# A change to a kernel

A Trainium2 kernel in Tile for eight cores. Each change is traced through the code before it is run; then its result is given, and at the end why.

## The inputs

From the reference program:

~~~python
D_MODEL = 2048
BATCH = 1
SEQ = 512
DEPTH = 1
D_MIX = D_MODEL
D_LRU = D_MIX // 2
D_RWKV = D_MIX - D_LRU
LRU_HEADS = 4
LRU_HEAD_DIM = D_LRU // LRU_HEADS
CONV_WIDTH = 4
LRU_C = 8.0
RWKV_HEAD_DIM = 64
RWKV_HEADS = D_RWKV // RWKV_HEAD_DIM
W_LORA = 64
A_LORA = 64
G_LORA = 160
RWKV_PROJ_W = 3 * D_RWKV + W_LORA + A_LORA + G_LORA
IN_W = 2 * D_LRU + RWKV_PROJ_W
D_FF = -(-8 * D_MODEL // (3 * 256)) * 256
N_MOD = 6
RMS_EPS = 1e-6
GN_EPS = 64e-5
L2_EPS = 1e-12
kernel_name = "hybrid_rglru_rwkv7_adaln_layer"
_IN_SPLITS = [D_LRU, 2 * D_LRU]
_RWKV_SPLITS = [int(s) for s in np.cumsum([D_RWKV, D_RWKV, D_RWKV, W_LORA, A_LORA])]
_first_inputs = setup_float32
~~~

The reference program's inputs, by name, type and shape, before any split over the cores:

~~~text
x: bfloat16 [1, 512, 2048]
c: bfloat16 [1, 2048]
w_ada: bfloat16 [1, 2048, 12288]
b_ada: bfloat16 [1, 12288]
norm_mix_g: bfloat16 [1, 2048]
w_in: bfloat16 [1, 2048, 5408]
conv_w: bfloat16 [1, 4, 1024]
conv_b: bfloat16 [1, 1024]
lru_wa: bfloat16 [1, 4, 256, 256]
lru_ba: bfloat16 [1, 1024]
lru_wx: bfloat16 [1, 4, 256, 256]
lru_bx: bfloat16 [1, 1024]
lru_lambda: bfloat16 [1, 1024]
rwkv_mu: bfloat16 [1, 3360]
rwkv_w0: bfloat16 [1, 1024]
rwkv_w2: bfloat16 [1, 64, 1024]
rwkv_a0: bfloat16 [1, 1024]
rwkv_a2: bfloat16 [1, 64, 1024]
rwkv_g2: bfloat16 [1, 160, 1024]
rwkv_k_k: bfloat16 [1, 1024]
rwkv_k_a: bfloat16 [1, 1024]
rwkv_r_k: bfloat16 [1, 16, 64]
rwkv_ln_g: bfloat16 [1, 1024]
rwkv_ln_b: bfloat16 [1, 1024]
w_out: bfloat16 [1, 2048, 2048]
norm_ffn_g: bfloat16 [1, 2048]
w_gu: bfloat16 [1, 2048, 11264]
w_down: bfloat16 [1, 5632, 2048]
final_norm_g: bfloat16 [2048]
~~~

## The kernel

This version passes the check below. Parts that the changes do not touch are left out, as marked.

~~~python
import concourse.bass as bass
from concourse import mybir
BF = mybir.dt.bfloat16
F32 = mybir.dt.float32
ACT = mybir.ActivationFunctionType
OP = mybir.AluOpType
AX = mybir.AxisListType
R8 = ("core_a", "core_b", "hbm")
GRP = [list(range(8))]
P = 128
T = 512
EXPM = -0.6065306597126334
K = 1024
def input_shard_spec():
    row = (None, R8)
    return {
        "norm_mix_g": row, "norm_ffn_g": row, "final_norm_g": (R8,),
        "conv_b": row, "lru_ba": row, "lru_bx": row, "lru_lambda": row,
        "rwkv_w0": row, "rwkv_a0": row, "rwkv_k_k": row, "rwkv_k_a": row,
        "rwkv_ln_g": row, "rwkv_ln_b": row,
        "conv_w": (None, None, R8), "rwkv_r_k": (None, R8, None),
        "rwkv_w2": (None, None, R8), "rwkv_a2": (None, None, R8), "rwkv_g2": (None, None, R8),
# ... lines 23 to 26 left out
def bc(ap, shape):
    return ap.broadcast_to(shape)
def kernel(tc, ins, outs):
    nc = tc.nc
    v, s, g, pe, sy = nc.vector, nc.scalar, nc.gpsimd, nc.tensor, nc.sync
# ... lines 32 to 36 left out
    ):
        EN = mybir.EngineType
# ... lines 39 to 41 left out
        def B(i, shape=None, dt=F32):
            cnt[0] += 1
            return psp.tile(shape or [P, 512], dt, name=f"b{i}_{cnt[0]}", offset=i * 2 * K)
        def L(shape, dt, name, off):
            return big.tile(shape, dt, name=name, offset=int(off * K))
# ... lines 47 to 53 left out
        wlo = L([P, 16, 288], BF, "wlo", 64.5)
# ... lines 55 to 59 left out
        ya = L([P, 8, T], BF, "ya", 94)
        yb = L([P, 8, T], BF, "yb", 102)
        u_all = L([P, 8, T], BF, "u_all", 110)
        wout = L([P, 16, 256], BF, "wout", 118)
        lo_all = L([P, 3, 8, 64], BF, "lo_all", 126)
        idf = cst.tile([P, P], F32, name="idf")
        idb = cst.tile([P, P], BF, name="idb")
        nidb = cst.tile([P, P], BF, name="nidb")
        bdb = cst.tile([P, P], BF, name="bdb")
        cent = cst.tile([P, P], BF, name="cent")
        bd64 = cst.tile([P, P], BF, name="bd64")
        onb = cst.tile([P, P], BF, name="onb")
        onf = cst.tile([P, P], F32, name="onf")
        mk2 = cst.tile([P, 2, P], BF, name="mk2")
        mkn = cst.tile([P, P], BF, name="mkn")
        v.memset(onf[:], 1.0)
        v.memset(onb[:], 1.0)
        g.affine_select(out=idf[:], in_=onf[:], pattern=[[1, P]], compare_op=OP.is_equal, fill=0.0, base=0, channel_multiplier=-1)
        for i, cmp in enumerate((OP.is_gt, OP.is_ge)):
            g.affine_select(out=mk2[:, i], in_=onb[:], pattern=[[1, P]], compare_op=cmp, fill=0.0, base=0, channel_multiplier=-1)
        g.affine_select(out=mkn[:], in_=onb[:], pattern=[[-1, P]], compare_op=OP.is_gt, fill=0.0, base=0, channel_multiplier=1)
        pid = nc.partition_id()
        DEP = mybir.DependencyInfo(mybir.DependencyClass.Sync, mybir.DependencyReason.DATA)
        iname = lambda i: getattr(i, "ins", i).name
        raw = lambda i: getattr(i, "ins", i)
        lds = []
        def ld(dst, src, after=(), depth=3):
            i = sy.dma_start(out=dst, in_=src)
            for a_ in after:
                tc.add_manual_dep(raw(i), iname(a_), DEP, reason="order")
            if len(lds) >= depth:
                tc.add_manual_dep(raw(i), iname(lds[-depth]), DEP, reason="throttle")
            lds.append(i)
            return i
        def ldt(dst, src, **kw):
            return sy.dma_start(out=dst, in_=src)
        tokt = cst.tile([1, 16], F32, name="tokt")
        ntok = [0]
        def token():
            i = g.memset(tokt[:, ntok[0]:ntok[0] + 1], 0.0)
            ntok[0] += 1
            return i
        cT = cst.tile([P, 16], BF, name="cT")
        sy.dma_start(out=cT[:], in_=ins["c"][0].rearrange("(p k) -> p k", k=16))
        nrow = cst.tile([4, P], BF, name="nrow")
        s.dma_start(out=nrow[0:2], in_=ins["norm_mix_g"][0].rearrange("(t p) -> t p", p=P))
        s.dma_start(out=nrow[2:4], in_=ins["norm_ffn_g"][0].rearrange("(t p) -> t p", p=P))
        sy.dma_start(out=xo[:], in_=ins["x"][0][ds(pid * 64, 64)])
        wada = ins["w_ada"][0].rearrange("(p k) (m c) -> p k m c", k=16, m=6)
        for m in range(2):
            sy.dma_start(out=wam[:, :, m], in_=wada[:, :, m, ds(pid * 256, 256)])
        brow = cst.tile([6, 256], BF, name="brow")
        sy.dma_start(out=brow[:], in_=ins["b_ada"][0].rearrange("(m c) -> m c", m=6)[:, ds(pid * 256, 256)])
        xin = ins["x"][0].rearrange("(a p) f -> p a f", p=P)
        row2 = cst.tile([14, P], BF, name="row2")
        mu_in = ins["rwkv_mu"]
        g.dma_start(out=row2[0:3], in_=mu_in[0, 0:3072].rearrange("(a x) -> a x", a=3)[:, ds(pid * P, P)])
        g.dma_start(out=row2[3:5], in_=mu_in[0, 3072:3328].rearrange("(a x) -> a x", a=2))
        g.dma_start(out=row2[5:6], in_=mu_in[0:1, 3232:3360])
        for i, n in enumerate(("rwkv_k_k", "rwkv_k_a", "rwkv_w0", "rwkv_a0")):
            g.dma_start(out=row2[6 + i:7 + i], in_=ins[n][0:1])
        g.dma_start(out=row2[10:14], in_=ins["conv_w"][0])
        win = ins["w_in"][0].rearrange("(k p) c -> p k c", p=P)
        def wload(w_, o_, after=(), n=2):
            e_ = 16 // n
            for q in range(n):
                ld(w_[:, q * e_:(q + 1) * e_], win[:, q * e_:(q + 1) * e_, ds(pid * P + o_, P)], after)
        w2p = cst.tile([P, P], BF, name="w2p")
        a2p = cst.tile([P, P], BF, name="a2p")
        g2a = cst.tile([P, P], BF, name="g2a")
        g2b = cst.tile([P, P], BF, name="g2b")
        row3 = cst.tile([7, P], BF, name="row3")
        wa_ = cst.tile([P, 2, P], BF, name="wa_")
        wx_ = cst.tile([P, 2, P], BF, name="wx_")
        xown = cst.tile([P, 4, 256], BF, name="xown")
        fgb = cst.tile([P, 256], BF, name="fgb")
        gfb = cst.tile([P, 256], BF, name="gfb_b")
# ... lines 137 to 146 left out
        mAK = cst.tile([P, 2, 64], BF, name="mAK")
        mAB = cst.tile([P, 2, 64], BF, name="mAB")
        mPN = cst.tile([P, 64], BF, name="mPN")
        id2 = cst.tile([P, 64], BF, name="id2")
        for a in range(2):
            h_ = slice(64 * a, 64 * a + 64)
            v.tensor_copy(mAK[h_], mk2[h_, :, h_])
            v.tensor_scalar(mAB[h_], mk2[h_, :, h_], -1.0, None, OP.mult)
# ... lines 155 to 157 left out
        gne = cst.tile([P, 1], F32, name="gne")
        rme = cst.tile([P, 1], F32, name="rme")
        v.memset(gne[:], 64e-5)
        v.memset(rme[:], 1e-6)
        nhf = cst.tile([P, 1], F32, name="nhf")
        v.memset(nhf[:], -0.5)
        gsa = cst.tile([P, 8, 2, 2], F32, name="gsa")
        shfa = cst.tile([P, 8, 2], BF, name="shfa")
        lo_s = cst.tile([P, 3, 64], BF, name="lo_s")
        cc1 = tc.collective(replica_groups=GRP, shared_outs=[xnA[:], gsa[:], lo_all[:], u_all[:]], sems=9)
        cc = cc1.__enter__()
        sem = list(cc.sems)
        def bcast(cx, dst, src, pat, sm):
            inc = cx.remote_dma_broadcast_einops(dst, src, remote_sem=sm, repeat=pat)
            cx.wait_inc(sm, inc, acquire=[dst])
        cs = cst.tile([P, 16], BF, name="cs")
        s.activation(cs[:], cT[:], ACT.Silu)
        s.preload_act_table_set("sigmoid_and_others")
        ssq = cst.tile([64, 2], F32, name="ssq")
        rsx = cst.tile([64, 1], F32, name="rsx")
# ... lines 178 to 186 left out
        v.tensor_copy(xs[:, 0:8], pxt[:, 0:8])
        s.copy(xs[:, 8:16], pxt[:, 8:16])
        xinc = [cc.remote_dma_broadcast_einops(xnA[:, :, 0:8], xs[:, 0:8], remote_sem=sem[5], repeat="R p k t -> S p R k t")]
        pr1 = B(6)
# ... lines 191 to 193 left out
        col1 = cst.tile([P, 16], F32, name="col1")
# ... lines 195 to 203 left out
        mod4 = cst.tile([P, 2, 2], F32, name="mod4")
        v.tensor_tensor(mod4[:], pa[:, 0:4].rearrange("p (m t) -> p m t", m=2), bada[:, 0:2], OP.add)
        gs = cst.tile([P, 2, 2], F32, name="gs")
        v.scalar_tensor_tensor(gs[:, 0], mod4[:, 1], 1.0, gmx, OP.add, OP.mult)
        v.tensor_copy(gs[:, 1], mod4[:, 0])
        ginc = cc.remote_dma_broadcast_einops(gsa[:], gs[:], remote_sem=sem[0], repeat="R p m t -> S p R m t")
        xinc.append(cc.remote_dma_broadcast_einops(xnA[:, :, 8:16], xs[:, 8:16], remote_sem=sem[8], repeat="R p k t -> S p R k t"))
        t0 = token()
        cc.wait_inc(sem[5], xinc[0], acquire=[xnA[:, :, 0:8]])
        cc.wait_inc(sem[0], ginc, acquire=[gsa[:]])
        cc.wait_inc(sem[8], xinc[1], acquire=[xnA[:, :, 8:16]])
        for q in range(2):
            ld(wlo[:, 8 * q:8 * q + 8], win[:, 8 * q:8 * q + 8, 5120:5408], (t0,))
        wload(wk, 3072)
        ldt(w2p[0:64], ins["rwkv_w2"][0])
        ldt(a2p[64:128], ins["rwkv_a2"][0], depth=4)
        for k in range(16):
            G_ = gsa[:, k // 2, 0, k % 2:k % 2 + 1]
            S_ = gsa[:, k // 2, 1, k % 2:k % 2 + 1]
            o_ = hT[:, k, 2:514].rearrange("p (r t) -> p r t", r=8)
            if k % 3 < 2:
                v.tensor_scalar(o_, xnA[:, :, k], G_, S_, OP.mult, OP.add)
            else:
                s.activation(o_, xnA[:, :, k], ACT.Identity, bias=S_, scale=G_)
        wa2 = L([P, 16, 4, 256], BF, "wa2", 0)
        rec_cm = tc.sbuf_pool(name="rec", bufs=1)
        rec = rec_cm.__enter__()
        def h1(n):
            return rec.tile([P, T], BF, tag="h1", bufs=10, name=n)
        def R_(shape, dt, n):
            return rec.tile(shape, dt, name=n)
        def l2(n):
            return rec.tile([P, T], F32, tag="l2", bufs=5, name=n)
        prf = cst.tile([P, 24], F32, name="prf")
# ... lines 238 to 240 left out
        omu = cst.tile([P, 6], F32, name="omu")
        v.tensor_scalar(omu[:], prf[:, 0:6], -1.0, 1.0, OP.mult, OP.add)
        ka1 = cst.tile([P, 1], F32, name="ka1")
        v.tensor_scalar(ka1[:], prf[:, 7:8], -1.0, 1.0, OP.mult, OP.add)
        def pc(i):
            return prf[:, i:i + 1]
        MU, KK, KA, W0, A0, CW, CB, BA, BX, LAM, LNG, LNB, RKP = 0, 6, 7, 8, 9, 10, 14, 15, 16, 17, 18, 19, 20
        def proj(w_, p_, ks):
            for k in ks:
                pe.matmul(p_[:], lhsT=w_[:, k], rhs=hT[:, k, 2:514], start=k == 0, stop=k == 15)
        def mix(src, i, out, tmp):
            s.activation(tmp[:], src[:], ACT.Identity, scale=omu[:, i:i + 1])
            v.tensor_copy(out[:, 0:1], tmp[:, 0:1])
            v.scalar_tensor_tensor(out[:, 1:T], src[:, 0:T - 1], pc(MU + i), tmp[:, 1:T], OP.mult, OP.add)
# ... lines 255 to 264 left out
        v.tensor_copy(hown[:], hT[:, :, ds(pid * 64 + 1, 65)])
        def warm(n, bank, rhs):
            pdm = B(bank)
            for _ in range(n):
                pe.matmul(pdm[:], lhsT=onb[:], rhs=rhs, start=True, stop=True)
# ... lines 270 to 272 left out
        for i, o_ in enumerate((0, 128, 160)):
# ... lines 274 to 287 left out
        fq = []
        def fill(n):
            for _ in range(n):
                if fq:
                    fq.pop(0)()
        def bg(w_, p_):
            for k in range(16):
                fq.append(lambda k=k: proj(w_, p_, (k,)))
# ... lines 296 to 350 left out
        def low(n):
            return tc.high_priority(offset=-n)
        vm = R_([P, T], BF, "vm")
        pv, pgt, pr = B(5), B(7), B(6)
# ... lines 355 to 365 left out
        hb = cst.tile([P, 2], F32, name="hb")
# ... lines 367 to 369 left out
        AK = R_([P, 2, 2, 4, 64], BF, "AK")
        def rot(n):
            return rec.tile([P, 2, 4, 64], BF, tag=n, bufs=2, name=n)
        def tsl(c):
            return slice(c * 64, c * 64 + 64)
# ... lines 375 to 378 left out
        PN, PT0 = rot("PN"), R_([P, 2, 4, 64], BF, "PT0")
        def pair(dst, w, lf, rf):
            for j in range(4):
                for a in range(2):
                    c = 2 * j + a
                    for h in range(2):
                        pe.matmul(dst[hsl[a], h, w * 256 + j * 64:w * 256 + j * 64 + 64], lhsT=lf(h, c), rhs=rf(h, c), start=True, stop=True)
# ... lines 386 to 395 left out
        def behind(i, j):
            tc.add_manual_dep(raw(i), iname(j), DEP, reason="order")
# ... lines 398 to 402 left out
        rkb = cst.tile([P, P], BF, name="rkb")
        g.tensor_scalar(rkb[:], bdb[:], pc(RKP), None, OP.mult)
        g.tensor_scalar(gl[:], gT[:], pc(LNG), 0.0, OP.mult, OP.add)
        def conv():
            behind(v.tensor_scalar(uf[:], plru[:], pc(CW + 3), pc(CB), OP.mult, OP.add), i_tt)
            for k in range(3):
                d = 3 - k
                v.scalar_tensor_tensor(uf[:, d:T], plru[:, 0:T - d], pc(CW + k), uf[:, d:T], OP.mult, OP.add)
# ... lines 411 to 413 left out
        RA = R_([P, 4, 2, 2, 64], BF, "RA")
        fill(6)
        pTT = B(2, [P, 512])
        pe.matmul(pTT[:], lhsT=idb[:], rhs=TTb[:].rearrange("p h j t -> p (h j t)"), start=True, stop=True, skip_group_check=True)
        PT = PT0
        for st in range(1, 6):
            pPn = B(4)
            pPt = B(3) if st < 5 else None
            for h in range(2):
                for j in range(4):
                    o_ = slice((h * 4 + j) * 64, (h * 4 + j) * 64 + 64)
                    for a in range(2):
                        pe.matmul(pPn[hsl[a], o_], lhsT=PT[hsl[a], h, j], rhs=PN[hsl[a], h, j], start=True, stop=True)
            if pPt is not None:
                for h in range(2):
                    for j in range(4):
                        o_ = slice((h * 4 + j) * 64, (h * 4 + j) * 64 + 64)
                        for a in range(2):
                            pe.matmul(pPt[hsl[a], o_], lhsT=PN[hsl[a], h, j], rhs=PT[hsl[a], h, j], start=True, stop=True)
            fill((5, 5, 6, 6, 5)[st - 1])
            nPN = rot("PN")
            v.tensor_copy(nPN[:].rearrange("p h j t -> p (h j t)"), pPn[:])
            PN = nPN
            if pPt is not None:
                nPT = rot("PT")
                s.copy(nPT[:].rearrange("p h j t -> p (h j t)"), pPt[:])
                PT = nPT
            for h in range(2):
                for j in range(4):
                    o_ = slice((h * 4 + j) * 64, (h * 4 + j) * 64 + 64)
                    for a in range(2):
                        pe.matmul(pTT[hsl[a], o_], lhsT=PN[hsl[a], h, j], rhs=TTb[hsl[a], h, j], start=False, stop=True,
                                  skip_group_check=True)
            if st == 5:
                mix(pr, 0, rm, mixB)
                v.tensor_tensor(ar[:, 1], c8(rm), E3p[:, :, 1:65], OP.mult)
                g.tensor_tensor(rk[:], rm[:], kp[:], OP.mult)
            TTb = rot("TTb")
            s.copy(TTb[:].rearrange("p h j t -> p (h j t)"), pTT[:])
            if st == 1:
                v.tensor_tensor(AK[:, 0], pp4(pAK0, 0), m4(mAK[:, 0]), OP.mult)
                pbt = B(1)
# ... lines 456 to 461 left out
                uinc = cc.remote_dma_broadcast_einops(u_all[:], ub[:], remote_sem=sem[2], repeat="R p t -> S p R t")
                tu_ = token()
            if st == 2:
                mix(pv, 2, vm, mixA)
                pbt = B(0)
                for j in range(4):
                    pe.matmul(pbt[:, j * P:(j + 1) * P], lhsT=bh[:, j * P:(j + 1) * P], rhs=nidb[:], start=True, stop=True)
                s.copy(btok[:].rearrange("p j x -> p (j x)"), pbt[:])
                lt = cst.tile([P, 8], F32, name="lt")
                v.tensor_scalar(lt[:, 0:1], pc(LAM), -1.0, pc(LAM), OP.mult, OP.max)
# ... lines 472 to 484 left out
                v.tensor_scalar(lt[:, 6:7], lt[:, 6:7], -4.0, None, OP.mult)
            if st == 3:
                pbt = B(1)
                for j in range(4):
                    pe.matmul(pbt[:, j * P:(j + 1) * P], lhsT=vm[:, j * P:(j + 1) * P], rhs=cent[:], start=True, stop=True)
                s.copy(vt[:].rearrange("p j x -> p (j x)"), pbt[:])
                pbt = B(0)
                for j in range(4):
                    pe.matmul(pbt[:, j * P:(j + 1) * P], lhsT=kh[:, j * P:(j + 1) * P], rhs=idb[:], start=True, stop=True)
                s.copy(ktok[:].rearrange("p j x -> p (j x)"), pbt[:])
            if st == 4:
                pak = B(0)
                for j in range(4):
                    for h in range(2):
                        o_ = slice((j * 2 + h) * 64, (j * 2 + h) * 64 + 64)
                        for a in range(2):
                            pe.matmul(pak[hsl[a], o_], lhsT=AK[hsl[a], 0, h, j], rhs=vt[hsl[a], j, h * 64:h * 64 + 64], start=True, stop=True)
                v.tensor_copy(RA[:, :, :, 1], pak[:].rearrange("p (j h x) -> p j h x", j=4, h=2))
        wo_in = ins["w_out"][0].rearrange("(k p) c -> p k c", p=P)
        ld(wout[:, 0:8], wo_in[:, 0:8], (tu_,))
        for m in range(3):
            for q in range(2):
                ld(wa2[:, 8 * q:8 * q + 8, m], wada[:, 8 * q:8 * q + 8, 2 + m, ds(pid * 256, 256)])
        ld(xown[:], xin[:, :, ds(pid * 256, 256)])
        ld(wout[:, 8:16], wo_in[:, 8:16])
        ldt(fgb[:], ins["final_norm_g"].rearrange("(o f) -> o f", o=1).broadcast_to([P, 256]), depth=4)
        ldt(gfb[:], ins["b_ada"][0:1, ds(pid * 256 + 5 * 2048, 256)].broadcast_to([P, 256]), depth=4)
        pP1 = B(5, [P, 2, 512])
        pair(pP1, 0, f_bh, f_rr)
        pair(pP1, 1, f_kh, f_rr)
        wguA = L([P, 16, 4, P], BF, "wguA", 32)
        guin = ins["w_gu"][0].rearrange("(k p) c -> p k c", p=P)
        def gload(dst, o_, n, after=(), depth=4):
            for q in range(2):
                src = guin[:, 8 * q:8 * q + 8, ds(pid * 704 + o_, n)]
                ld(dst[:, 8 * q:8 * q + 8], src if n <= P else src.rearrange("p k (m c) -> p k m c", c=P), after, depth)
        UP = 5632
        gload(wguA[:, :, 0:2], 0, 256, (), 3)
        pX = B(3, [P, 4, 2, 128])
        Xb = R_([P, 4, 2, 2, 64], BF, "Xb")
        for j in range(4):
            for h in range(2):
                for a in range(2):
                    pe.matmul(pX[hsl[a], j, h], lhsT=TTb[hsl[a], h, j], rhs=RA[hsl[a], j, h].rearrange("p w x -> p (w x)"),
                              start=True, stop=True)
        for gi in range(2):
            (s.copy if gi == 0 else v.tensor_copy)(
                Xb[:, 2 * gi:2 * gi + 2].rearrange("p j h w x -> p j h (w x)"), pX[:, 2 * gi:2 * gi + 2])
        v.tensor_tensor(AB1[:], pp4(pP1, 0), m4(mAB[:, 1]), OP.mult)
        v.tensor_tensor(AK[:, 1], pp4(pP1, 1), m4(mAK[:, 1]), OP.mult)
        s.preload_act_table_set("gelu_apprx_tanh_and_others")
        fill(5)
        pMN = B(0, [P, 2, 2, 4, 64])
        MT = R_([P, 4, 2, 64], BF, "MT")
        ND = R_([P, 4, 2, 64], F32, "ND")
        RT = R_([P, 4, 2, 64], BF, "RT")
        for j in range(4):
            for h in range(2):
                for a in range(2):
                    W_, XV = Xb[hsl[a], j, h, 0], Xb[hsl[a], j, h, 1]
                    bk, kk_ = btok[hsl[a], j, hsl[h]], ktok[hsl[a], j, hsl[h]]
                    vv = vt[hsl[a], j, hsl[h]]
                    pe.matmul(pMN[hsl[h], a, 0, j], lhsT=W_, rhs=bk, start=True, stop=True)
                    pe.matmul(pMN[hsl[h], a, 1, j], lhsT=bk, rhs=XV, start=True, stop=False)
                    pe.matmul(pMN[hsl[h], a, 1, j], lhsT=kk_, rhs=vv, start=False, stop=True)
        pRT = B(5, [P, 2, 512])
        for j in range(4):
# ... lines 552 to 554 left out
        cc.wait_inc(sem[2], uinc, acquire=[u_all[:]])
        up = R_([P, 2, T], BF, "up")
        v.tensor_copy(up[:], u_all[:, ds((pid // 2) * 2, 2)])
        pgr, pgi = B(4), B(3)
        for p_, w_ in ((pgr, wa_), (pgi, wx_)):
            for k in range(2):
                pe.matmul(p_[:], lhsT=w_[:, k], rhs=up[:, k], start=k == 0, stop=k == 1)
        ge = h1("ge")
        rg, ig, aa, m2 = l2("rg"), l2("ig"), l2("aa"), l2("m2")
        fill(6)
        e4 = eG[:].rearrange("p (j a) -> p a j", a=2)
        ja = lambda t_: t_[:].rearrange("p j a x -> p a j x")
        s.copy(ja(MT), pMN[:, :, 0])
        v.tensor_tensor(ja(RT), pRT[:, :, 0:256].rearrange("p a (j t) -> p a j t", j=4),
                        ar[:, 1].rearrange("p (j a) t -> p a j t", a=2), OP.add)
        v.tensor_tensor(ja(ND), pMN[:, :, 1], bc(e4.unsqueeze(3), [P, 2, 4, 64]), OP.mult)
        def lru1():
            s.activation(rg[:], pgr[:], ACT.Tanh, bias=hb[:, 0:1], scale=0.5)
            s.activation(ig[:], pgi[:], ACT.Tanh, bias=hb[:, 1:2], scale=0.5)
            s.activation(ge[:], pgt[:], ACT.Gelu_apprx_tanh)
            s.preload_act_table_set("natural_log_exp_and_others")
            s.activation(m2[:], rg[:], ACT.Exp, scale=lt[:, 7:8], bias=lt[:, 7:8])
            s.activation(aa[:], rg[:], ACT.Exp, scale=lt[:, 6:7], bias=lt[:, 6:7])
            g.tensor_scalar(ig[:], ig[:], 1.0, 0.5, OP.add, OP.mult)
            v.tensor_scalar(m2[:], m2[:], 1.0, -1e-38, OP.subtract, OP.min)
            g.tensor_tensor(ig[:], ig[:], uf[:], OP.mult)
            s.activation(m2[:], m2[:], ACT.Ln, scale=-1.0)
            s.activation(m2[:], m2[:], ACT.Exp, scale=0.5)
            v.memset(m2[:, 0:1], 1.0)
        ysq = h1("ysq")
        rs = R_([P, T], F32, "rs")
        t1 = R_([P, T], F32, "t1")
        ybo = R_([P, T], BF, "ybo")
        yao = R_([P, T], BF, "yao")
        bvg = R_([P, T], F32, "bvg")
        pY = B(0, [P, 2, 512])
        fsc = cst.tile([P, 1], F32, name="fsc")
        def ylocal(j):
            js = slice(j * 64, j * 64 + 64)
            for h in range(2):
                for a in range(2):
                    pe.matmul(pY[hsl[h], a, js], lhsT=vt[hsl[a], j, hsl[h]], rhs=AK[hsl[a], 1, h, j],
                              start=j == 0, stop=False, skip_group_check=True)
                    pe.matmul(pY[hsl[h], a, js], lhsT=Xb[hsl[a], j, h, 1], rhs=AB1[hsl[a], h, j],
                              start=False, stop=False, skip_group_check=True)
        NDc = ND[:].rearrange("p j a x -> p (j a) x")
        MTc = MT[:].rearrange("p j a x -> p (j a) x")
        RTc = RT[:].rearrange("p j a x -> p (j a) x")
        Sb = rec.tile([P, 64], BF, tag="Sb", bufs=8, name="Sb")
        v.tensor_copy(Sb[:], NDc[:, 0])
        DD = cst.tile([P, 8], F32, name="DD")
        v.tensor_tensor(DD[:, 0:7], eG[:, 0:7], eG[:, 1:8], OP.mult)
        def ft(n):
            return rec.tile([P, 64], F32, tag=n, bufs=2, name=n)
# ... lines 609 to 613 left out
        def ada(m, t):
            for k in range(16):
                pe.matmul(pm[:, m * 2 + t:m * 2 + t + 1], lhsT=wa2[:, k, m, t * P:(t + 1) * P], rhs=cs[:, k:k + 1],
                          start=k == 0, stop=k == 15)
        for c in range(1, 7):
            pS = pSs[:, 64 * c:64 * c + 64]
            ada((c - 1) // 2, (c - 1) % 2)
            if 2 <= c <= 5:
                ylocal(c - 2)
            for h in range(2):
                pe.matmul(pS[hsl[h], 0:64], lhsT=MTc[hsl[h], c], rhs=Sb[hsl[h]], start=True, stop=True)
            Sb = rec.tile([P, 64], BF, tag="Sb", bufs=8, name="Sb")
            Sbs.append(Sb)
# ... lines 627 to 630 left out
            if c < 6:
                qD = ft("qD")
                v.scalar_tensor_tensor(qD[:], pS[:, 0:64], DD[:, c:c + 1], ee[:], OP.mult, OP.add)
            if c == 1:
                lru1()
        assert not fq
        fence = v.tensor_copy(fsc[:], pY[:, 1, 255:256])
        for c in range(1, 8):
            for h in range(2):
                i_ = pe.matmul(pY[hsl[h], c % 2, c // 2 * 64:c // 2 * 64 + 64], lhsT=Sbs[c][hsl[h]], rhs=RTc[hsl[h], c], start=False,
                               stop=True, skip_group_check=True)
                behind(i_, fence)
        cc1.__exit__(None, None, None)
        z_all = L([P, 8, 2, 514], BF, "z_all", 48)
        ssg = cst.tile([8, T], F32, name="ssg")
        cz = tc.collective(replica_groups=GRP, shared_outs=[ya[:], yb[:], shfa[:], z_all[:, :, :, 2:514], ssg[:]], sems=10)
        cc = cz.__enter__()
        sem = list(cc.sems)
        sends = []
        def send(dst, src, pat="R p t -> S p R t"):
            sm = sem[len(sends)]
            sends.append((sm, cc.remote_dma_broadcast_einops(dst, src, remote_sem=sm, repeat=pat), dst))
        def recv(i):
            cc.wait_inc(sends[i][0], sends[i][1], acquire=[sends[i][2]])
        mod6 = cst.tile([P, 3, 2], F32, name="mod6")
        v.tensor_tensor(mod6[:], pm[:, 0:6].rearrange("p (m t) -> p m t", m=3), bada[:, 2:5], OP.add)
        shf = cst.tile([P, 2], BF, name="shf")
        v.tensor_copy(shf[:], mod6[:, 1])
        Gf = cst.tile([P, 2], F32, name="Gf")
        v.scalar_tensor_tensor(Gf[:], mod6[:, 2], 1.0, gfn, OP.add, OP.mult)
        hss = [slice(0, 256), slice(256, 512)]
        pbo = B(5)
        pe.matmul(pbo[:], lhsT=rkb[:], rhs=rk[:], start=True, stop=True)
        pvr = B(2)
        def gna(hf):
            hs = hss[hf]
            yv = pY[:, :, hf * 128:hf * 128 + 128].rearrange("p a (j t) -> p j a t", t=64)
            r4 = lambda t_: t_[:, hs].rearrange("p (j a t) -> p j a t", a=2, t=64)
            s.activation(r4(ysq), yv, ACT.Square)
            pe.matmul(pvr[:, hs], lhsT=bd64[:], rhs=ysq[:, hs], start=True, stop=True)
            s.activation(rs[:, hs], pvr[:, hs], ACT.Ln, bias=gne[:])
            s.activation(rs[:, hs], rs[:, hs], ACT.Exp, scale=-0.5)
            return yv, r4
        def gnb(hf, yv, r4):
            hs = hss[hf]
            v.tensor_tensor(r4(t1), yv, r4(gl), OP.mult)
            v.tensor_tensor(t1[:, hs], t1[:, hs], rs[:, hs], OP.mult)
            v.tensor_tensor(ybo[:, hs], t1[:, hs], bvg[:, hs], OP.add)
        def lru3(hf):
            hs = hss[hf]
            v.tensor_tensor(ig[:, hs], ig[:, hs], m2[:, hs], OP.mult)
            v.tensor_tensor_scan(rg[:, hs], aa[:, hs], ig[:, hs], rg[:, 255:256] if hf else 0.0, OP.mult, OP.add)
            return v.tensor_tensor(yao[:, hs], rg[:, hs], ge[:, hs], OP.mult)
        def bonus(hf, after):
            hs = hss[hf]
            behind(v.tensor_tensor(bvg[:, hs], pbo[:, hs], vm[:, hs], OP.mult), after)
            v.scalar_tensor_tensor(bvg[:, hs], bvg[:, hs], pc(LNB), gT[:, hs], OP.add, OP.mult)
        i_ya = lru3(0)
        y0 = gna(0)
        y1 = gna(1)
        bonus(0, i_ya)
        gnb(0, *y0)
        i_ya = lru3(1)
        bonus(1, i_ya)
        gnb(1, *y1)
        send(shfa[:], shf[:])
        for hf in range(2):
            send(ya[:, :, hss[hf]], yao[:, hss[hf]])
            send(yb[:, :, hss[hf]], ybo[:, hss[hf]])
        for i in range(5):
            recv(i)
        pxo = B(6, [P, 2, 512], BF)
        for t in range(2):
            for q in range(4):
                pe.transpose(pxo[:, t, q * P:(q + 1) * P], xown[:, q, t * P:(t + 1) * P], idb[:])
        xoT = rec.tile([P, 2, 512], BF, name="xoT")
        s.copy(xoT[:], pxo[:])
        warm(5, 4, vm[:])
        def gw(m, k):
            return wguA[:, k, m] if m < 4 else wguB[:, k, m - 4]
        x2T = L([P, 2, T], F32, "x2T", 110)
        zz = L([P, 2, T], BF, "zz", 114)
        sqz = L([P, 2, T], BF, "sqz", 116)
        rsb = L([P, T], F32, "rsb", 126)
        ssl = cst.tile([1, T], F32, name="ssl")
        po = [[B(4), B(7)], [B(3), B(5)]]
        v.tensor_copy(z_all[:, :, :, 1], shfa[:])
        for hf in range(2):
            hs = hss[hf]
            for t in range(2):
                for k in range(8):
                    pe.matmul(po[hf][t][:, 0:256], lhsT=wout[:, k, t * P:(t + 1) * P], rhs=ya[:, k, hs], start=k == 0, stop=False)
            for t in range(2):
                for k in range(8):
                    pe.matmul(po[hf][t][:, 0:256], lhsT=wout[:, 8 + k, t * P:(t + 1) * P], rhs=yb[:, k, hs], start=False, stop=k == 7)
                v.scalar_tensor_tensor(x2T[:, t, hs], po[hf][t][:, 0:256], mod6[:, 0, t:t + 1], xoT[:, t, hs], OP.mult, OP.add)
                s.activation(sqz[:, t, hs], x2T[:, t, hs], ACT.Square)
                v.tensor_scalar(zz[:, t, hs], x2T[:, t, hs], Gf[:, t:t + 1], None, OP.mult)
                if hf == 0:
                    send(z_all[:, :, t, 2:258], zz[:, t, hs])
            if hf == 0:
                zt = token()
            pss = B(6)
            for t in range(2):
                pe.matmul(pss[:, 0:256], lhsT=onb[:], rhs=sqz[:, t, hs], start=t == 0, stop=t == 1)
            s.copy(ssl[0:1, hs], pss[0:1, 0:256])
            if hf:
                send(z_all[:, :, :, 258:514], zz[:, :, hs], "R p t s -> S p R t s")
            send(ssg[0:8, hs], ssl[0:1, hs], "R p t -> S (R p) t")
        for i in range(5, 10):
            recv(i)
        cz.__exit__(None, None, None)
        wguB = L([P, 16, 7, P], BF, "wguB", 64.5)
        gload(wguA[:, :, 2:4], UP, 256, (zt,))
        gload(wguB[:, :, 0, 0:64], 640, 64)
        gload(wguB[:, :, 0, 64:128], UP + 640, 64)
        gload(wguB[:, :, 1:3], 256, 256)
        gload(wguB[:, :, 3:5], UP + 256, 256)
        gload(wguB[:, :, 5], 512, P)
        gload(wguB[:, :, 6], UP + 512, P)
        ld(wa2[:, :, 3], wada[:, :, 5, ds(pid * 256, 256)])
        wd = L([P, 8, 5, 256], BF, "wd", 0)
        wdh = L([P, 4, 256], BF, "wdh", 20)
        x2k = L([P, 4, 256], F32, "x2k", 22)
        wdin = ins["w_down"][0].rearrange("(r q) f -> r q f", r=8)
        wdp = wdin.rearrange("(a b) q f -> b q a f", b=2)
        for b in range(2):
            ld(wdh[64 * b:64 * b + 64], wdp[b, 640:704])
        for r in range(8):
            ld(wd[:, r], wdin[r, 0:640].rearrange("(i p) f -> p i f", p=P))
        rec_cm.__exit__(None, None, None)
        ffn_cm = tc.sbuf_pool(name="ffn", bufs=1)
        ffn = ffn_cm.__enter__()
        act_all = ffn.tile([P, 8, 5, T], BF, name="act_all")
        act_h = ffn.tile([P, 9, T], BF, name="act_h")
        ca = tc.collective(replica_groups=GRP, shared_outs=[act_all[:], act_h[:]], sems=2)
        cc = ca.__enter__()
        sem = list(cc.sems)
        shb = cst.tile([P, 11], F32, name="shb")
        banks = [(7, 4), (6, 2), (3, 5)]
        bi = [0]
        def ftile(dt, n, bufs=2):
            return ffn.tile([P, 256], dt, tag=n, bufs=bufs, name=n)
        def rstd(h2):
            hs2 = slice(h2 * 256, h2 * 256 + 256)
            prs = B(h2)
            pe.matmul(prs[:, 0:256], lhsT=onf[0:8], rhs=ssg[0:8, hs2], start=True, stop=True)
            s.preload_act_table_set("natural_log_exp_and_others")
            s.activation(rsb[:, hs2], prs[:, 0:256], ACT.Ln, scale=1.0 / 2048, bias=rme[:])
            s.activation(rsb[:, hs2], rsb[:, hs2], ACT.Exp, scale=-0.5)
        def gu(m, hf, bk):
            p_ = B(bk)
            r_ = slice(1, 258) if hf == 0 else slice(258, 514)
            n = 257 if hf == 0 else 256
            for n_, k in enumerate([*range(0, 16, 2), *range(1, 16, 2)]):
                pe.matmul(p_[:, 0:n], lhsT=gw(m, k), rhs=z_all[:, k // 2, k % 2, r_], start=n_ == 0, stop=n_ == 15)
            if hf == 0:
                s.copy(shb[:, m:m + 1], p_[:, 0:1])
                return p_[:, 1:257]
            return p_[:, 0:256]
        for hf in range(2):
            hs = slice(hf * 256, hf * 256 + 256)
            inc = 0
            for n_i, i in enumerate((1, 2, 0, 3, 4, 5)):
                bk = banks[bi[0] % 3]
                bi[0] += 1
                n = 64 if i == 0 else P
                if i == 0:
                    pgx = gu(4, hf, bk[0])
                    gp_, up_ = pgx[0:64], pgx[64:128]
                    gb, ub_ = shb[0:64, 4:5], shb[64:128, 4:5]
                else:
                    mg, mu_ = ((0, 2), (1, 3), (5, 7), (6, 8), (9, 10))[i - 1]
                    pg_, pu_ = gu(mg, hf, bk[0]), gu(mu_, hf, bk[1])
                    gp_, up_ = pg_, pu_
                    gb, ub_ = shb[:, mg:mg + 1], shb[:, mu_:mu_ + 1]
                if hf == 0 and n_i == 0:
                    rstd(0)
                if hf == 0 and n_i == 4:
                    rstd(1)
                if hf == 1 and i == 2:
# ... lines 812 to 814 left out
                    gfc = cst.tile([P, 256], F32, name="gfc")
# ... lines 816 to 822 left out
                if i == 0:
# ... lines 824 to 827 left out
                    for b in range(2):
                        inc += cc.remote_dma_broadcast_einops(act_h[64 * b:64 * b + 64, 1 - b:9 - b, hs], ac[0:64],
                                                              remote_sem=sem[hf], repeat="R p t -> S p R t")
                else:
                    v.tensor_tensor(tu[:], up_, rsb[:, hs], OP.mult)
                    v.scalar_tensor_tensor(ac[:], tu[:], ub_, sg[:], OP.add, OP.mult)
# ... lines 834 to 837 left out
        for t in range(2):
            px2 = B(t)
            for q in range(4):
                pe.transpose(px2[:, q * P:(q + 1) * P], x2T[:, t, q * P:(q + 1) * P], idf[:])
            s.copy(x2k[:, :, t * P:(t + 1) * P], px2[:].rearrange("p (q f) -> p q f", q=4))
        x3_all = L([P, 4, 8, 129], F32, "x3_all", 32)
        ots = [L([P, 8, 256], BF, f"ot{q}", 64.5 + 4 * q) for q in range(4)]
        cf = tc.collective(replica_groups=GRP, shared_outs=[x3_all[:]], sems=4)
        cc = cf.__enter__()
        sem = list(cc.sems)
        oin = outs[0][0].rearrange("(q p) f -> p q f", p=P)
        s.preload_act_table_set("natural_log_exp_and_others")
        ms.__exit__(None, None, None)
        ms = tc.manual_schedule(engines={EN.Activation, EN.SP, EN.Pool, EN.PE, EN.DVE})
        ms.__enter__()
        tinc = []
        def finish(q):
            cc.wait_inc(sem[q], tinc[q], acquire=[x3_all[:, q]])
            sr = ffn.tile([P, 1], F32, tag="sr", bufs=2, name="sr")
# ... lines 857 to 867 left out
        for q in range(4):
# ... lines 869 to 877 left out
            x3 = ffn.tile([P, 256], F32, tag="x3", bufs=2, name="x3")
            v.tensor_tensor(x3[:], pd[:, 0:256], gfc[:], OP.mult)
            v.tensor_tensor(x3[:], x3[:], x2k[:, q], OP.add)
            pay = ffn.tile([P, 129], F32, tag="pay", bufs=2, name="pay")
            jk = ffn.tile([P, 256], BF, tag="jk", bufs=2, name="jk")
# ... lines 883 to 892 left out
~~~

## The check

Each version is built for the chip and then run in the instruction-level simulator with its race detector on. The run must end, and the outputs must be finite and agree with the reference within bounds. A version can fail by a data race, a semaphore race, a deadlock, NaN or inf, wrong values, a read of memory that it has not written, or a refusal by the build. The simulator fills memory that was never written with NaN and refuses most reads of bytes that still belong to an earlier tile. Tile gives a tile its slot at its first write; tiles of one tag take their slots in the order in which the code first writes them, while other ready work may be reordered; a deadlock over slots is found when the kernel is built.

## Change 1, to the kernel above

~~~diff
--- before.py
+++ after.py
@@ -108,6 +108,8 @@
         wada = ins["w_ada"][0].rearrange("(p k) (m c) -> p k m c", k=16, m=6)
         for m in range(2):
             sy.dma_start(out=wam[:, :, m], in_=wada[:, :, m, ds(pid * 256, 256)])
+        win = ins["w_in"][0].rearrange("(k p) c -> p k c", p=P)
+        sy.dma_start(out=wlo[:, 0:4], in_=win[:, 0:4, 5120:5408])
         brow = cst.tile([6, 256], BF, name="brow")
         sy.dma_start(out=brow[:], in_=ins["b_ada"][0].rearrange("(m c) -> m c", m=6)[:, ds(pid * 256, 256)])
         xin = ins["x"][0].rearrange("(a p) f -> p a f", p=P)
@@ -212,8 +214,8 @@
         cc.wait_inc(sem[5], xinc[0], acquire=[xnA[:, :, 0:8]])
         cc.wait_inc(sem[0], ginc, acquire=[gsa[:]])
         cc.wait_inc(sem[8], xinc[1], acquire=[xnA[:, :, 8:16]])
-        for q in range(2):
-            ld(wlo[:, 8 * q:8 * q + 8], win[:, 8 * q:8 * q + 8, 5120:5408], (t0,))
+        for a_, b_ in ((4, 10), (10, 16)):
+            ld(wlo[:, a_:b_], win[:, a_:b_, 5120:5408], (t0,))
         wload(wk, 3072)
         ldt(w2p[0:64], ins["rwkv_w2"][0])
         ldt(a2p[64:128], ins["rwkv_a2"][0], depth=4)
@@ -430,7 +432,7 @@
                         o_ = slice((h * 4 + j) * 64, (h * 4 + j) * 64 + 64)
                         for a in range(2):
                             pe.matmul(pPt[hsl[a], o_], lhsT=PN[hsl[a], h, j], rhs=PT[hsl[a], h, j], start=True, stop=True)
-            fill((5, 5, 6, 6, 5)[st - 1])
+            fill((5, 5, 6, 6, 2)[st - 1])
             nPN = rot("PN")
             v.tensor_copy(nPN[:].rearrange("p h j t -> p (h j t)"), pPn[:])
             PN = nPN
@@ -514,12 +516,13 @@
         pair(pP1, 1, f_kh, f_rr)
         wguA = L([P, 16, 4, P], BF, "wguA", 32)
         guin = ins["w_gu"][0].rearrange("(k p) c -> p k c", p=P)
-        def gload(dst, o_, n, after=(), depth=4):
-            for q in range(2):
+        def gload(dst, o_, n, after=(), depth=4, qs=range(2)):
+            for q in qs:
                 src = guin[:, 8 * q:8 * q + 8, ds(pid * 704 + o_, n)]
                 ld(dst[:, 8 * q:8 * q + 8], src if n <= P else src.rearrange("p k (m c) -> p k m c", c=P), after, depth)
         UP = 5632
         gload(wguA[:, :, 0:2], 0, 256, (), 3)
+        gload(wguA[:, :, 2:4], UP, 256, (), 3, (0,))
         pX = B(3, [P, 4, 2, 128])
         Xb = R_([P, 4, 2, 2, 64], BF, "Xb")
         for j in range(4):
@@ -533,7 +536,7 @@
         v.tensor_tensor(AB1[:], pp4(pP1, 0), m4(mAB[:, 1]), OP.mult)
         v.tensor_tensor(AK[:, 1], pp4(pP1, 1), m4(mAK[:, 1]), OP.mult)
         s.preload_act_table_set("gelu_apprx_tanh_and_others")
-        fill(5)
+        fill(3)
         pMN = B(0, [P, 2, 2, 4, 64])
         MT = R_([P, 4, 2, 64], BF, "MT")
         ND = R_([P, 4, 2, 64], F32, "ND")
@@ -561,7 +564,7 @@
                 pe.matmul(p_[:], lhsT=w_[:, k], rhs=up[:, k], start=k == 0, stop=k == 1)
         ge = h1("ge")
         rg, ig, aa, m2 = l2("rg"), l2("ig"), l2("aa"), l2("m2")
-        fill(6)
+        fill(2)
         e4 = eG[:].rearrange("p (j a) -> p a j", a=2)
         ja = lambda t_: t_[:].rearrange("p j a x -> p a j x")
         s.copy(ja(MT), pMN[:, :, 0])
@@ -571,7 +574,6 @@
         def lru1():
             s.activation(rg[:], pgr[:], ACT.Tanh, bias=hb[:, 0:1], scale=0.5)
             s.activation(ig[:], pgi[:], ACT.Tanh, bias=hb[:, 1:2], scale=0.5)
-            s.activation(ge[:], pgt[:], ACT.Gelu_apprx_tanh)
             s.preload_act_table_set("natural_log_exp_and_others")
             s.activation(m2[:], rg[:], ACT.Exp, scale=lt[:, 7:8], bias=lt[:, 7:8])
             s.activation(aa[:], rg[:], ACT.Exp, scale=lt[:, 6:7], bias=lt[:, 6:7])
@@ -581,6 +583,7 @@
             s.activation(m2[:], m2[:], ACT.Ln, scale=-1.0)
             s.activation(m2[:], m2[:], ACT.Exp, scale=0.5)
             v.memset(m2[:, 0:1], 1.0)
+            s.preload_act_table_set("gelu_apprx_tanh_and_others")
         ysq = h1("ysq")
         rs = R_([P, T], F32, "rs")
         t1 = R_([P, T], F32, "t1")
@@ -617,6 +620,7 @@
                           start=k == 0, stop=k == 15)
         for c in range(1, 7):
             pS = pSs[:, 64 * c:64 * c + 64]
+            fill((0, 2, 2, 2, 2, 1, 0)[c])
             ada((c - 1) // 2, (c - 1) % 2)
             if 2 <= c <= 5:
                 ylocal(c - 2)
@@ -634,6 +638,8 @@
             if c == 1:
                 lru1()
         assert not fq
+        s.activation(ge[:], pgt[:], ACT.Gelu_apprx_tanh)
+        s.preload_act_table_set("natural_log_exp_and_others")
         fence = v.tensor_copy(fsc[:], pY[:, 1, 255:256])
         for c in range(1, 8):
             for h in range(2):
@@ -668,9 +674,11 @@
             r4 = lambda t_: t_[:, hs].rearrange("p (j a t) -> p j a t", a=2, t=64)
             s.activation(r4(ysq), yv, ACT.Square)
             pe.matmul(pvr[:, hs], lhsT=bd64[:], rhs=ysq[:, hs], start=True, stop=True)
+            return yv, r4
+        def gnr(hf):
+            hs = hss[hf]
             s.activation(rs[:, hs], pvr[:, hs], ACT.Ln, bias=gne[:])
             s.activation(rs[:, hs], rs[:, hs], ACT.Exp, scale=-0.5)
-            return yv, r4
         def gnb(hf, yv, r4):
             hs = hss[hf]
             v.tensor_tensor(r4(t1), yv, r4(gl), OP.mult)
@@ -688,6 +696,8 @@
         i_ya = lru3(0)
         y0 = gna(0)
         y1 = gna(1)
+        gnr(0)
+        gnr(1)
         bonus(0, i_ya)
         gnb(0, *y0)
         i_ya = lru3(1)
@@ -705,7 +715,7 @@
                 pe.transpose(pxo[:, t, q * P:(q + 1) * P], xown[:, q, t * P:(t + 1) * P], idb[:])
         xoT = rec.tile([P, 2, 512], BF, name="xoT")
         s.copy(xoT[:], pxo[:])
-        warm(5, 4, vm[:])
+        warm(4, 4, vm[:])
         def gw(m, k):
             return wguA[:, k, m] if m < 4 else wguB[:, k, m - 4]
         x2T = L([P, 2, T], F32, "x2T", 110)
@@ -715,11 +725,23 @@
         ssl = cst.tile([1, T], F32, name="ssl")
         po = [[B(4), B(7)], [B(3), B(5)]]
         v.tensor_copy(z_all[:, :, :, 1], shfa[:])
-        for hf in range(2):
-            hs = hss[hf]
+        shb = cst.tile([P, 11], F32, name="shb")
+        def gu(m, hf, bk):
+            p_ = B(bk)
+            r_ = slice(1, 258) if hf == 0 else slice(258, 514)
+            n = 257 if hf == 0 else 256
+            for n_, k in enumerate([*range(0, 16, 2), *range(1, 16, 2)]):
+                pe.matmul(p_[:, 0:n], lhsT=gw(m, k), rhs=z_all[:, k // 2, k % 2, r_], start=n_ == 0, stop=n_ == 15)
+            if hf == 0:
+                s.copy(shb[:, m:m + 1], p_[:, 0:1])
+                return p_[:, 1:257]
+            return p_[:, 0:256]
+        def pya(hf):
             for t in range(2):
                 for k in range(8):
-                    pe.matmul(po[hf][t][:, 0:256], lhsT=wout[:, k, t * P:(t + 1) * P], rhs=ya[:, k, hs], start=k == 0, stop=False)
+                    pe.matmul(po[hf][t][:, 0:256], lhsT=wout[:, k, t * P:(t + 1) * P], rhs=ya[:, k, hss[hf]], start=k == 0, stop=False)
+        def pyb(hf):
+            hs = hss[hf]
             for t in range(2):
                 for k in range(8):
                     pe.matmul(po[hf][t][:, 0:256], lhsT=wout[:, 8 + k, t * P:(t + 1) * P], rhs=yb[:, k, hs], start=False, stop=k == 7)
@@ -728,20 +750,29 @@
                 v.tensor_scalar(zz[:, t, hs], x2T[:, t, hs], Gf[:, t:t + 1], None, OP.mult)
                 if hf == 0:
                     send(z_all[:, :, t, 2:258], zz[:, t, hs])
-            if hf == 0:
-                zt = token()
+        def ssum(hf):
+            hs = hss[hf]
             pss = B(6)
             for t in range(2):
                 pe.matmul(pss[:, 0:256], lhsT=onb[:], rhs=sqz[:, t, hs], start=t == 0, stop=t == 1)
             s.copy(ssl[0:1, hs], pss[0:1, 0:256])
-            if hf:
-                send(z_all[:, :, :, 258:514], zz[:, :, hs], "R p t s -> S p R t s")
             send(ssg[0:8, hs], ssl[0:1, hs], "R p t -> S (R p) t")
-        for i in range(5, 10):
+        pya(0)
+        pyb(0)
+        zt = token()
+        pya(1)
+        ssum(0)
+        pyb(1)
+        send(z_all[:, :, :, 258:514], zz[:, :, hss[1]], "R p t s -> S p R t s")
+        recv(5)
+        recv(6)
+        gu_first = gu(0, 0, 7)
+        ssum(1)
+        for i in range(7, 10):
             recv(i)
         cz.__exit__(None, None, None)
         wguB = L([P, 16, 7, P], BF, "wguB", 64.5)
-        gload(wguA[:, :, 2:4], UP, 256, (zt,))
+        gload(wguA[:, :, 2:4], UP, 256, (zt,), 4, (1,))
         gload(wguB[:, :, 0, 0:64], 640, 64)
         gload(wguB[:, :, 0, 64:128], UP + 640, 64)
         gload(wguB[:, :, 1:3], 256, 256)
@@ -766,7 +797,6 @@
         ca = tc.collective(replica_groups=GRP, shared_outs=[act_all[:], act_h[:]], sems=2)
         cc = ca.__enter__()
         sem = list(cc.sems)
-        shb = cst.tile([P, 11], F32, name="shb")
         banks = [(7, 4), (6, 2), (3, 5)]
         bi = [0]
         def ftile(dt, n, bufs=2):
@@ -778,16 +808,6 @@
             s.preload_act_table_set("natural_log_exp_and_others")
             s.activation(rsb[:, hs2], prs[:, 0:256], ACT.Ln, scale=1.0 / 2048, bias=rme[:])
             s.activation(rsb[:, hs2], rsb[:, hs2], ACT.Exp, scale=-0.5)
-        def gu(m, hf, bk):
-            p_ = B(bk)
-            r_ = slice(1, 258) if hf == 0 else slice(258, 514)
-            n = 257 if hf == 0 else 256
-            for n_, k in enumerate([*range(0, 16, 2), *range(1, 16, 2)]):
-                pe.matmul(p_[:, 0:n], lhsT=gw(m, k), rhs=z_all[:, k // 2, k % 2, r_], start=n_ == 0, stop=n_ == 15)
-            if hf == 0:
-                s.copy(shb[:, m:m + 1], p_[:, 0:1])
-                return p_[:, 1:257]
-            return p_[:, 0:256]
         for hf in range(2):
             hs = slice(hf * 256, hf * 256 + 256)
             inc = 0
@@ -801,7 +821,8 @@
                     gb, ub_ = shb[0:64, 4:5], shb[64:128, 4:5]
                 else:
                     mg, mu_ = ((0, 2), (1, 3), (5, 7), (6, 8), (9, 10))[i - 1]
-                    pg_, pu_ = gu(mg, hf, bk[0]), gu(mu_, hf, bk[1])
+                    pg_ = gu_first if (hf, n_i) == (0, 0) else gu(mg, hf, bk[0])
+                    pu_ = gu(mu_, hf, bk[1])
                     gp_, up_ = pg_, pu_
                     gb, ub_ = shb[:, mg:mg + 1], shb[:, mu_:mu_ + 1]
                 if hf == 0 and n_i == 0:
~~~

### Trace

1. Hunks in order.
 - `win` is defined earlier, and `wlo[:, 0:4]` is loaded on SP before `brow`. The later `wlo` loads become 4:10 and 10:16.
 - `fill` at st 5 goes 5 to 2, before pMN 5 to 3, after `ge = h1("ge")` 6 to 2. `fill((0, 2, 2, 2, 2, 1, 0)[c])` is added in the c loop.
 - `gload` gains `qs`; half of `wguA[:, :, 2:4]` loads early, half at the old place.
 - The Gelu into `ge` moves from `lru1` to after `assert not fq`; table preloads move with it.
 - `gna` is split into `gna` and `gnr` (bank 2, `rs`).
 - `warm` goes 5 to 4.
 - The output projection is split into `pya`, `pyb`, `ssum`; sends and recvs are reordered; `gu(0, 0, 7)` runs inside `cz`; `shb` and `gu` move up; the FFN loop uses `gu_first`.

2. Are the bytes of `wlo` complete, and free at the new time? The new writes are 0:4, 4:10, 10:16, so all 16 rows are covered. `ins["w_in"]` is an input, so early reading is sound, and `win` is rebound later to the same view. `wlo` is 16·288·2 = 9216 B, at 64.5 to 73.5 KiB. The lines placing its early neighbours (47 to 53, 55 to 59) are left out. No printed buffer overlaps it before `wguB`, which is loaded at the end of `cz`. An overlap with an earlier tile would be ordered by tile release. The new DMA does not join `lds`, so it adds no throttle edge.

3. Does the queue of background matmuls still drain? Removed: 3 + 2 + 4 = 9. Added for c = 1..6: 2 + 2 + 2 + 2 + 1 + 0 = 9. The total is equal, so `assert not fq` gets the same count.

4. Is any projection read before its last queued matmul? `mix(pv, 2, vm, mixA)` at st 2 sees unchanged earlier fills. `mix(pr, 0, rm, mixB)` at st 5 runs after `fill(2)` instead of `fill(5)`. In the earlier version 11 pops remained after that mix, and pr must have been complete by then. One projection is 16 entries, so the final 16 entries belong to one read later, which is pgt. Now 3 + 2 + 9 = 14 pops remain at most, and 14 ≤ 16, so all remaining ones are pgt's and pr is complete. Its sole printed reader, the Gelu, is now after c = 6.

5. Does spreading pgt's matmuls into the c loop make a cycle? PE order at c = 1 is two fills, then `ada(0, 0)`. `ada` needs `wa2` (0 to 32 KiB). If pgt's weights lay there, the load would wait for the fill at c = 5, behind `ada` on PE. The offsets are in the left-out lines. Printed extents leave 73.5 to 94 KiB between `wlo` and `ya`, enough for five 4 KiB projection weights, and `wguB` ends at 92.5 KiB, so that place is consistent and outside `wa2` and `wguA`. `hT` is also read until c = 5; `z_all` at 48 KiB is only entered after the loop. Likewise the banks of pm and pSs are not printed: bank 7 for either would put pgt's late writes behind a wait for its own release. Banks 2 to 6 are available to them as earlier tiles end, so no printed line gives such a cycle.

6. Does `ge` arrive before use and keep its slot order? It is written once, after the loop, and `ysq`, the next printed tile of tag h1, is first written in `gna` afterwards, so the order ge, ysq holds. `lru3(0)` reads `ge` later in code. Tables: `lru1` ends by loading the gelu set, the Gelu runs, then `natural_log_exp_and_others` is loaded before Square, Ln, Exp. The Trainium skill's ScalarE page says cheap functions such as copy are in every set, so copies in between are sound.

7. `gna`/`gnr`: PE writes `pvr[:, 0:256]` then `pvr[:, 256:512]`, each a single start=True group, in bank 2. ACT does both Squares, then Ln from each half. Could the second matmul's start destroy the first half? The Trainium skill's PSUM page states that the first-matmul flag clears bits, not data, and nothing accumulates here. ACT against PE in one bank is serialised by Tile. `gnb` reads `rs` after both `gnr` calls.

8. Early `wguA` load. `wguA` is 16·4·128·2 = 16 KiB at 32 to 48, already entered by the preceding gload. New: rows 0:8 of m 2:4 with `qs=(0,)`; later rows 8:16 with `(1,)`. Together rows 0:16. For n = 256 the source becomes [P, 8, 2, 128], matching the destination. The throttle points at `lds[-3]`, an earlier load; no backward edge arises.

9. Send indices against recv. Before `cz`'s z part: shfa 0, ya 1 and 3, yb 2 and 4. Then `pyb(0)` sends 5 (t=0) and 6 (t=1); `ssum(0)` sends 7; z second half 8; `ssum(1)` sends 9. Waits: 0 to 4, then 5, 6, then 7, 8, 9. Ten semaphores, each used once, each with its own increment. All cores run the same order, so index meanings agree.

10. Can recv 5 and 6 hang? A peer's sends 5 and 6 follow only `pya(0)`, `pyb(0)`, which need recvs 0 to 4. Send 9 comes after `gu_first`, which needs only peers' 5 and 6. No cycle.

11. What does `gu_first` read? `z_all[:, k // 2, k % 2, 1:258]`: column 1 from `v.tensor_copy(z_all[:, :, :, 1], shfa[:])`, columns 2 to 257 from sends 5 and 6, both acquired. Send 8 lands at 258:514, disjoint. Weights `gw(0, k)` are `wguA[:, k, 0]`, loaded by the first gload; `wguB`, not yet bound, is not touched for m = 0. Accumulation is k order with start at n_ 0 and stop at 15.

12. Bank 7: `po[0][1]` is last read in `pyb(0)`, before gu. Until its use in the FFN loop, the printed banks are 6 (ssum), 0 (rstd), 4 (`gu(2, 0, 4)`), then (6, 2), (3, 5); bank 7 returns at n_i = 3. `gu_first` equals what n_i = 0, i = 1 wanted: mg = 0, bank 7. `shb[:, 0:1]` is written by the moved `s.copy` into the moved tile, then read as `gb`.

13. `po` halves: `pya(1)` starts banks 3 and 5 before `ssum(0)` uses bank 6; banks 4 and 7 are complete by then. `ssl` halves are written by separate ssums. `zt` is still taken after sends 5 and 6.

14. Forecast: the riskiest access is the read of `z_all` inside the open collective; `recv(5)`, `recv(6)` and the column-1 copy close it. The residue is the unseen placement of pm, pSs and the projection weights in step 5. No fault is established by the printed lines, so a pass is expected.

Verdict before the run: it passes the check (chance of passing: 80 in 100).

### Result

The version passed the check.

## Why change 1 passed

A near version failed with a data race:

~~~text
concourse.bass_interp.WorkerRaceCondition: Worker process crashed during simulation: 1 (exit code 1), 2 (exit code 1), 4 (exit code 1), 5 (exit code 1)
Worker 1 raised bass_rust.RaceCondition: Multi-core race on z_all_1386: prior op issued by core 0, current op issued by core 0 (detected on core 0)
READ(z_all_1386) without proper synchronization with prior op WRITE(z_all_1386) that updates collective_5_88 to 18, but this READ only waited on collective_5_88 >= 16.
[cut]
~~~

From that version to this one:

~~~diff
--- before.py
+++ after.py
@@ -765,7 +765,9 @@
         pyb(1)
         send(z_all[:, :, :, 258:514], zz[:, :, hss[1]], "R p t s -> S p R t s")
+        recv(5)
+        recv(6)
         gu_first = gu(0, 0, 7)
         ssum(1)
-        for i in range(5, 10):
+        for i in range(7, 10):
             recv(i)
         cz.__exit__(None, None, None)
~~~

The place most easily broken is the `gu` call moved inside the open collective: `gu_first = gu(0, 0, 7)` reads `z_all[:, k // 2, k % 2, 1:258]`. Columns 2 to 257 are pushed by every core in sends 5 and 6, and the local engines know nothing of the landing.

The deciding rule, a settled fact of the tools, is that `cc.wait_inc`, as this kernel calls it, holds no engine. It declares a count, and of the reads and writes on this core of the buffer in `acquire=`, only the later ones wait for it. So `recv(5)` and `recv(6)` must stand before the matmuls in the code. They do, and column 1 comes from `v.tensor_copy(z_all[:, :, :, 1], shfa[:])`.

The near version declared all five receives after `gu_first`. Its message names a READ of `z_all_1386` that waited only for `collective_5_88 >= 16`, while a WRITE brings it to 18. The 16 is likely the earlier total of that slot, and the 2 one sender's push, here core 0's own. The message does not name the instruction, but in the near version only the `gu_first` matmuls read `z_all` ahead of the receives.

`ssum(1)` and receives 7 to 9 can follow: send 8, already issued before `recv(5)`, lands at 258:514, outside the columns read, and `ssg` is read only later, in `rstd`.

The trace in hindsight. The forecast was right. Step 11 decided it: it lists who writes `z_all` columns 1 to 257 and finds `recv(5)` and `recv(6)` before the read; step 14 names this same access as the riskiest, and the near version's race confirms it.

Step 10 is false in "which need recvs 0 to 4": `pya(0)` and `pyb(0)` read only the first halves of `ya` and `yb`, acquired by receives 1 and 2. It is also false in "needs only peers' 5 and 6": column 1, copied from `shfa`, needs push 0 as well. The absence of a cycle stands. Two harmless slips: in step 1 no table preload moves, since the diff adds two and removes none; in step 11 the accumulation is not in k order but takes the even k first, then the odd.

Step 4's order of the queued projections and step 5's places for `pm`, `pSs` and the weights rested on left-out lines. The pass settles those doubts for the simulator; the chip was not run. Recounted: 9 fills removed, 9 added; 14 left after the two at st 5.

To carry over. When a read of a remotely written buffer is moved earlier inside a collective, check that the `wait_inc` with that buffer in `acquire=` for each push into the columns read stands before the read in the code.
